# Regrouping the chunk-level W, U and state-update products of the delta rule into 64×64 PE tiles, with U spread over two PSUM banks

A Trainium2 kernel in raw Bass, reviewed for correctness before it was run.

## The reference

~~~python
import math
import jax
import jax.numpy as jnp
from jax import lax
import numpy as np
D_MODEL = 2048
BATCH = 1
SEQ = 256
DEPTH = 2
HEAD_DIM = 128
DN_HEADS = 6
DN_CONV = 4
DN_CHUNK = 64
POOL_WINDOWS = (2, 4, 8, 16)
POOL_GROUPS = 4
POOL_GROUP_DIM = 128
SWA_HEADS = 6
SWA_KV_HEADS = 2
SWA_WINDOW = 128
SWA_BLOCK = 128
ROPE_THETA = 10000.0
D_FF = 5632
FFN_CONV = 3
NORM_EPS = 1e-6
DN_W = DN_HEADS * HEAD_DIM
POOL_W = POOL_GROUPS * POOL_GROUP_DIM
SWA_W = SWA_HEADS * HEAD_DIM
SWA_KV_W = SWA_KV_HEADS * HEAD_DIM
MIX_W = DN_W + POOL_W + SWA_W
IN_SIZES = (3 * DN_W, DN_W, DN_HEADS, DN_HEADS, POOL_W, SWA_W, SWA_KV_W, SWA_KV_W)
IN_W = int(sum(IN_SIZES))
IN_OFFSETS = tuple(int(v) for v in np.cumsum(IN_SIZES)[:-1])
kernel_name = "hybrid_parallel_heads_deltanet_pool_swa"
def rms_norm(x, w):
    xf = x.astype(jnp.float32)
    y = xf * lax.rsqrt(jnp.mean(xf * xf, axis=-1, keepdims=True) + NORM_EPS)
    return (y * w.astype(jnp.float32)).astype(x.dtype)
def l2_norm(x):
    return x * lax.rsqrt(jnp.sum(x * x, axis=-1, keepdims=True) + NORM_EPS)
def causal_dwconv(x, w):
    K = w.shape[0]
    T = x.shape[1]
    xp = jnp.pad(x, ((0, 0), (K - 1, 0), (0, 0)))
    return sum(xp[:, k:k + T] * w[k] for k in range(K))
def rope(x, cos, sin):
    xf = x.astype(jnp.float32)
    x1, x2 = jnp.split(xf, 2, axis=-1)
    return jnp.concatenate([x1 * cos - x2 * sin, x2 * cos + x1 * sin], axis=-1).astype(x.dtype)
def unit_lower_inverse(lmat):
    C = lmat.shape[-1]
    eye = jnp.eye(C, dtype=jnp.float32)
    nil = -lmat
    inv = eye + nil
    powk = nil
    for _ in range(int(math.log2(C)) - 1):
        powk = jnp.matmul(powk, powk)
        inv = jnp.matmul(inv, eye + powk)
    return inv
def chunk_gated_delta_rule(q, k, v, g, beta):
    B, T, H, D = q.shape
    C = DN_CHUNK
    N = T // C
    q, k, v = (t.reshape(B, N, C, H, D) for t in (q, k, v))
    g = g.reshape(B, N, C, H)
    beta = beta.reshape(B, N, C, H)
    gc = jnp.cumsum(g, axis=2)
    gct = jnp.moveaxis(gc, 2, 3)
    idx = jnp.arange(C)
    causal = idx[:, None] >= idx[None, :]
    strict = idx[:, None] > idx[None, :]
    decay = jnp.exp(jnp.where(causal, gct[..., :, None] - gct[..., None, :], -jnp.inf))
    kb = k * beta[..., None]
    vb = v * beta[..., None]
    lmat = jnp.where(strict, jnp.einsum('bnihd,bnjhd->bnhij', kb, k) * decay, 0.0)
    tinv = unit_lower_inverse(lmat)
    eg = jnp.exp(gc)[..., None]
    u = jnp.einsum('bnhij,bnjhd->bnihd', tinv, vb)
    w = jnp.einsum('bnhij,bnjhd->bnihd', tinv, kb * eg)
    a_intra = jnp.einsum('bnihd,bnjhd->bnhij', q, k) * decay
    g_last = gc[:, :, -1:, :]
    q_dec = q * eg
    k_dec = k * jnp.exp(g_last - gc)[..., None]
    cdec = jnp.exp(g_last[:, :, 0, :])
    def step(S, xs):
        u_n, w_n, q_n, k_n, a_n, c_n = xs
        v_new = u_n - jnp.einsum('bchk,bhkv->bchv', w_n, S)
        o_n = jnp.einsum('bchk,bhkv->bchv', q_n, S) + jnp.einsum('bhij,bjhv->bihv', a_n, v_new)
        S = S * c_n[:, :, None, None] + jnp.einsum('bchk,bchv->bhkv', k_n, v_new)
        return S, o_n
    xs = tuple(jnp.moveaxis(t, 1, 0) for t in (u, w, q_dec, k_dec, a_intra, cdec))
    S0 = jnp.zeros((B, H, D, D), jnp.float32)
    _, o = lax.scan(step, S0, xs)
    return jnp.moveaxis(o, 0, 1).reshape(B, T, H, D)
def gated_deltanet(p_qkv, p_z, p_b, p_a, conv_w, a_log, dt_bias, norm_w):
    B, T, _ = p_qkv.shape
    f32 = jnp.float32
    qkv = jax.nn.silu(causal_dwconv(p_qkv, conv_w)).astype(f32)
    q, k, v = jnp.split(qkv, 3, axis=-1)
    shp = (B, T, DN_HEADS, HEAD_DIM)
    q = l2_norm(q.reshape(shp)) * (HEAD_DIM ** -0.5)
    k = l2_norm(k.reshape(shp))
    v = v.reshape(shp)
    beta = jax.nn.sigmoid(p_b.astype(f32))
    g = -jnp.exp(a_log.astype(f32)) * jax.nn.softplus(p_a.astype(f32) + dt_bias.astype(f32))
    o = chunk_gated_delta_rule(q, k, v, g, beta)
    o = rms_norm(o, norm_w) * jax.nn.silu(p_z.astype(f32).reshape(shp))
    return o.reshape(B, T, DN_W).astype(p_qkv.dtype)
def multiscale_pool(p_pool, pool_w, pool_scale):
    B, T, _ = p_pool.shape
    xg = p_pool.astype(jnp.float32).reshape(B, T, POOL_GROUPS, POOL_GROUP_DIM)
    cs = jnp.cumsum(xg, axis=1)
    t = jnp.arange(T)
    outs = []
    for gi, win in enumerate(POOL_WINDOWS):
        c = cs[:, :, gi]
        prev = jnp.pad(c, ((0, 0), (win, 0), (0, 0)))[:, :T]
        cnt = jnp.minimum(t + 1, win).astype(jnp.float32)
        outs.append((c - prev) / cnt[None, :, None] - xg[:, :, gi])
    y = jnp.stack(outs, axis=2)
    y = jnp.einsum('btgc,gcd->btgd', y, pool_w.astype(jnp.float32))
    return (y.reshape(B, T, POOL_W) * pool_scale.astype(jnp.float32)).astype(p_pool.dtype)
def band_blocks(t, blk):
    B, T = t.shape[:2]
    nb = T // blk
    tp = jnp.pad(t, ((0, 0), (blk, 0), (0, 0), (0, 0))).reshape(B, nb + 1, blk, *t.shape[2:])
    return jnp.concatenate([tp[:, :-1], tp[:, 1:]], axis=2)
def band_mask(nb, blk):
    ii = jnp.arange(blk)[:, None]
    jj = jnp.arange(2 * blk)[None, :]
    diff = blk + ii - jj
    in_win = (diff >= 0) & (diff < SWA_WINDOW)
    blk_idx = jnp.arange(nb)[:, None, None]
    return in_win[None] & ((blk_idx > 0) | (jj >= blk)[None])
def swa_sink_attention(p_q, p_k, p_v, sinks, cos, sin):
    B, T, _ = p_q.shape
    G = SWA_HEADS // SWA_KV_HEADS
    bq = SWA_BLOCK
    nb = T // bq
    q = rope(p_q.reshape(B, T, SWA_HEADS, HEAD_DIM), cos, sin)
    k = rope(p_k.reshape(B, T, SWA_KV_HEADS, HEAD_DIM), cos, sin)
    v = p_v.reshape(B, T, SWA_KV_HEADS, HEAD_DIM)
    qb = q.reshape(B, nb, bq, SWA_KV_HEADS, G, HEAD_DIM)
    kb = band_blocks(k, bq)
    vb = band_blocks(v, bq)
    s = jnp.einsum('bnihgd,bnjhd->bnhgij', qb, kb, preferred_element_type=jnp.float32) * (HEAD_DIM ** -0.5)
    s = jnp.where(band_mask(nb, bq)[None, :, None, None], s, -jnp.inf)
    sink = jnp.broadcast_to(
        sinks.astype(jnp.float32).reshape(SWA_KV_HEADS, G)[None, None, :, :, None, None],
        s.shape[:-1] + (1,))
    p = jax.nn.softmax(jnp.concatenate([s, sink], axis=-1), axis=-1)[..., :-1]
    o = jnp.einsum('bnhgij,bnjhd->bnihgd', p.astype(v.dtype), vb)
    return o.reshape(B, T, SWA_W)
def conv_glu_ffn(h, w_up, conv_w, conv_b, w_down):
    u = causal_dwconv(h @ w_up, conv_w) + conv_b
    a, b = jnp.split(u, 2, axis=-1)
    return (jax.nn.silu(a) * b) @ w_down
def setup_inputs(seed: int = 0) -> dict:
    key = jax.random.key(seed)
    ks = jax.random.split(key, 24)
    f32 = jnp.float32
    def nrm(k, shape, scale):
        return jax.random.normal(k, shape, f32) * scale
    def gain(k, shape):
        return 1.0 + 0.02 * jax.random.normal(k, shape, f32)
    x = jax.random.normal(ks[0], (BATCH, SEQ, D_MODEL), f32)
    offs = jax.random.randint(ks[1], (BATCH, 1), 0, 1024)
    positions = (offs + jnp.arange(SEQ)[None, :]).astype(jnp.int32)
    dt = jnp.exp(jax.random.uniform(ks[2], (DEPTH, DN_HEADS), f32, math.log(1e-3), math.log(1e-1)))
    return {
        "x": x,
        "positions": positions,
        "norm_mix_pre": gain(ks[3], (DEPTH, D_MODEL)),
        "w_in": nrm(ks[4], (DEPTH, D_MODEL, IN_W), D_MODEL ** -0.5),
        "dn_conv_w": nrm(ks[5], (DEPTH, DN_CONV, 3 * DN_W), DN_CONV ** -0.5),
        "dn_a_log": jnp.log(jax.random.uniform(ks[6], (DEPTH, DN_HEADS), f32, 1.0, 16.0)),
        "dn_dt_bias": dt + jnp.log(-jnp.expm1(-dt)),
        "dn_norm_w": gain(ks[7], (DEPTH, HEAD_DIM)),
        "pool_w": nrm(ks[8], (DEPTH, POOL_GROUPS, POOL_GROUP_DIM, POOL_GROUP_DIM), POOL_GROUP_DIM ** -0.5),
        "pool_scale": gain(ks[9], (DEPTH, POOL_W)),
        "swa_sinks": nrm(ks[10], (DEPTH, SWA_HEADS), 1.0),
        "w_out": nrm(ks[11], (DEPTH, MIX_W, D_MODEL), MIX_W ** -0.5),
        "norm_mix_post": gain(ks[12], (DEPTH, D_MODEL)),
        "norm_ffn_pre": gain(ks[13], (DEPTH, D_MODEL)),
        "ffn_w_up": nrm(ks[14], (DEPTH, D_MODEL, 2 * D_FF), D_MODEL ** -0.5),
        "ffn_conv_w": nrm(ks[15], (DEPTH, FFN_CONV, 2 * D_FF), FFN_CONV ** -0.5),
        "ffn_conv_b": nrm(ks[16], (DEPTH, 2 * D_FF), 0.01),
        "ffn_w_down": nrm(ks[17], (DEPTH, D_FF, D_MODEL), D_FF ** -0.5),
        "norm_ffn_post": gain(ks[18], (DEPTH, D_MODEL)),
    }
def reference(x, positions, norm_mix_pre, w_in, dn_conv_w, dn_a_log, dn_dt_bias, dn_norm_w,
              pool_w, pool_scale, swa_sinks, w_out, norm_mix_post, norm_ffn_pre,
              ffn_w_up, ffn_conv_w, ffn_conv_b, ffn_w_down, norm_ffn_post):
    inv_freq = 1.0 / (ROPE_THETA ** (jnp.arange(0, HEAD_DIM, 2, dtype=jnp.float32) / HEAD_DIM))
    ang = positions.astype(jnp.float32)[..., None] * inv_freq
    cos = jnp.cos(ang)[:, :, None, :]
    sin = jnp.sin(ang)[:, :, None, :]
    for l in range(DEPTH):
        h = rms_norm(x, norm_mix_pre[l])
        p = h @ w_in[l]
        dn_qkv, dn_z, dn_b, dn_a, p_pool, sq, sk, sv = jnp.split(p, IN_OFFSETS, axis=-1)
        y_dn = gated_deltanet(dn_qkv, dn_z, dn_b, dn_a, dn_conv_w[l], dn_a_log[l], dn_dt_bias[l], dn_norm_w[l])
        y_pool = multiscale_pool(p_pool, pool_w[l], pool_scale[l])
        y_swa = swa_sink_attention(sq, sk, sv, swa_sinks[l], cos, sin)
        mix = jnp.concatenate([y_dn, y_pool, y_swa], axis=-1) @ w_out[l]
        x = x + rms_norm(mix, norm_mix_post[l])
        h = rms_norm(x, norm_ffn_pre[l])
        f = conv_glu_ffn(h, ffn_w_up[l], ffn_conv_w[l], ffn_conv_b[l], ffn_w_down[l])
        x = x + rms_norm(f, norm_ffn_post[l])
    return x
_drawn_inputs = setup_inputs
def setup_inputs(seed=0):
    import zlib
    import numpy as np
    out = dict(_drawn_inputs(seed))
    spreads = {}
    factors = {'dn_norm_w': 3.948, 'pool_scale': 3.342, 'ffn_conv_b': 4.825, 'norm_ffn_post': 3.385}
    for name, (base, spread) in spreads.items():
        noise = np.random.default_rng([zlib.crc32(name.encode()), seed]).standard_normal(out[name].shape)
        drawn = base * np.exp(spread * noise) if base else spread * noise
        out[name] = jnp.asarray(drawn.astype(out[name].dtype))
    for name, factor in factors.items():
        out[name] = (out[name] * factor).astype(out[name].dtype)
    return out
~~~

## The kernel before

This version passed the check below.

Parts that the change does not touch are left out, as marked.

~~~python
from contextlib import ExitStack
import concourse.bass as bass
import itertools
import numpy as np
from concourse import mybir
F32 = mybir.dt.float32
F32R = mybir.dt.float32r
I32 = mybir.dt.int32
ALU = mybir.AluOpType
ACT = mybir.ActivationFunctionType
AX = mybir.AxisListType
P = 128
D = 2048
T = 256
TT = T // P
KT = D // P
DEPTH = 2
HD = 128
DN_H = 6
DN_TILES = 3 * DN_H
DN_TAPS = 4
CH = 64
NG = 3
WINDOWS = (2, 4, 8, 16)
NPOOL = 4
SWA_H, SWA_KV = 6, 2
REP = SWA_H // SWA_KV
FF = 5632
FT = FF // P
FFN_TAPS = 3
EPS = 1e-6
QSCALE = HD ** -0.5
MAGIC = 12582912.0
COL_Z = 3 * DN_H * HD
COL_BA = COL_Z + DN_H * HD
COL_POOL = COL_BA + 2 * DN_H
COL_SQ = COL_POOL + NPOOL * P
COL_SK = COL_SQ + SWA_H * HD
COL_SV = COL_SK + SWA_KV * HD
NBA = 2 * DN_H
N2 = 2 * NBA
GW_ALL = KT * NBA
GW_BOTH = KT * N2 + P - N2
N_IN, N_OUT, N_UP, N_DOWN = 20, KT // 2, 2 * FT // 2, FT // 2
P_IN, P_OUT, P_UP, P_DOWN = 0, N_IN, N_IN + N_OUT, N_IN + N_OUT + N_UP
PAIRS = P_DOWN + N_DOWN
N_TILES = 2 * (N_IN - 2)
SUBS = 4 * PAIRS
HEAD = [(COL_SK, 40), (COL_SV, 42), (COL_SQ, 0), (COL_SQ + 256, 2), (COL_SQ + 512, 4)]
P_GROUP, P_POOL = 6, 18
T_SQ, T_POOL, T_DN, T_QKV, T_Z, T_SK, T_SV = 0, 6, 10, 16, 34, 40, 42
OUT_TILES = [T_SQ, T_SQ + 2, T_SQ + 4, T_DN, T_DN + 2, T_POOL, T_POOL + 2, T_DN + 4]
OUT_ROWS = [10, 12, 14, 0, 2, 6, 8, 4]
EARLY = 5
SOON = 3
N_SOON = EARLY + SOON
OUT_SUBS = ([("c2", x) for x in range(EARLY)] + [("c3", x) for x in range(SOON)]
            + [(kind, x) for x in range(EARLY) for kind in (("k0", "k1") if x < SOON else ("k0", "k1", "c3"))]
            + [(kind, x) for x in range(EARLY, 8) for kind in ("k0", "k1", "c2", "c3")])
LAST = ((0, 0), (0, 1), (0, 2), (1, 0), (1, 1), (0, 3), (1, 2), (1, 3))
X_REST = {12: 5, 14: 6, 16: 7}
X_FREE = [2, 2, 2, 2, 3]
X_ACT = {6: 0, 7: 1, 8: 2, 9: 3, 10: 4}
X_DVE = {5: 0, 6: 1, 7: 2, 8: 3, 9: 4}
BANKS = (((2, 3, 0, 4), (6, 7, 1, 5)), ((1, 5, 0, 2), (6, 7, 3, 4)))
TURNED = tuple([(a, 0), (b, 0)] + [(bank, n) for bank in rest for n in range(2)]
               for a, b, rest in ((1, 0, (5, 6, 7, 3, 4, 6, 7)), (0, 4, (3, 6, 7, 1, 5, 6, 7))))
ALL_PLACES = {n: n for n in range(16)}
FILL_SWA = dict(scores=8, turned=4, out=4)
FILL_FULL = dict(turned=8, normed=2, products=2, n_turned=1, residual=(1, 1, 1, 1, 1), step=(1, 1, 1, 1, 2), uw=2,
                 states=(0.5, 0.5, 0.5, 0.5), steps=(0.5, 0.5, 0.5), out=2.5, end=0)
FILL_LAST = dict(turned=7, normed=2, products=2, n_turned=1, residual=(1, 1, 1, 1, 1), step=(1, 1, 1, 1, 1), uw=2,
                 states=(0.5, 0.5, 0.5, 0.5), steps=(0.5, 0.5, 0.5), out=2.5, end=2)
HALVES_SWA = {1: (0, 0), 3: (0, 1), 5: (1, 0), 7: (1, 1)}
HALVES_FULL = {1: (0, 0), 2: (0, 1), 5: (1, 0), 7: (1, 1), 9: (2, 0), 11: (2, 1), 13: (3, 0), 15: (3, 1)}
HALVES_LAST = {1: (0, 0), 3: (0, 1), 6: (1, 0), 7: (1, 1)}
SUMS_SWA = {3: (0, 1), 5: (1, 0), 7: (1, 1)}
SUMS_FULL = {1: (0, 0), 2: (0, 1), 5: (1, 0), 6: (1, 1), 8: (2, 0), 11: (3, 0), 15: (3, 1)}
SUMS_LAST = {1: (0, 0), 5: (1, 0)}
FEW_LATER = {0: 0, 1: 1, 2: 2, 4: 3, 5: 4, 7: 5, 8: 6, 9: 7, 10: 8, 11: 9, 12: 10, 14: 11, 15: 12}
FEW_PLACES = {0: 0, 1: 1, 2: 2, 4: 3, 6: 4, 8: 5, 9: 6, 10: 7, 11: 8, 12: 9, 13: 10, 14: 11, 15: 12}
R_PRE, R_FFN, R_DNC, R_PS = 0, KT, 2 * KT, 2 * KT + DN_TAPS * DN_TILES
R_DNW = R_PS + NPOOL
R_ONE = R_DNW + 1
R_FC = R_ONE
R_FB = R_FC + FFN_TAPS * 2 * FT
R_ALL = R_FB + 2 * FT
FROWS = R_ALL - R_ONE
C_ID, C_TWO = 0, P
C_U, C_LS, C_BD = P + NBA, 2 * P + NBA, 3 * P + NBA
C_SWA = 4 * P + NBA
C_UP = C_LS + CH
C_COR = C_SWA + 3 * P
C_INVF = C_COR + NPOOL * 16
C_SGN = C_INVF + 1
C_IDP = C_SGN + 1
C_ALL = C_IDP + CH
# ... lines 98 to 119 left out
def trunk(nc, a, out):
    with ExitStack() as ctx:
        def sb(name, shape, dt=F32):
            return ctx.enter_context(nc.sbuf_tensor(name, shape, dt))
        used = {}
        def sem(name):
            if name not in used:
                used[name] = ctx.enter_context(nc.semaphore(name))
# ... lines 128 to 154 left out
        mhalf = sb("mhalf", [P, 16])
        inv_rms = sb("inv_rms", [P, T])
        scaled = sb("scaled", [P, 2, 2, T])
        gate_half = scaled[:, 0, 0, :]
        ps = ctx.enter_context(nc.psum_tensor("ps", [P, 8, 512], F32))
        ident = const[:, C_ID:C_ID + P]
        two_rows = const[:, C_TWO:C_U]
        upper = const[:, C_U:C_U + P]
        lower_p, upper_p, ident_p = (const[:, c0:c0 + CH] for c0 in (C_LS, C_UP, C_IDP))
        block = const[:, C_BD:C_BD + P]
        inv_pair = inv_rms[:].unsqueeze(1).broadcast_to([P, 2, T])
        h_tok = scr[:, 0:8, :].rearrange("p a (b n) -> p (a b n)", b=1).rearrange("p (t d) -> p t d", t=TT)
        w_post = scr[:, 8:12, :]
        squares = scr[:, 12:16, :]
        y_ab = scr[:, 16:18, :].rearrange("p a (b n) -> p a b n", b=2)
        half = scr[:, 0:2, :].rearrange("p a (b n) -> p a b n", b=2)
        summed = scr[:, 2:4, :].rearrange("p a (b n) -> p a b n", b=2)
        (q_s, k_s, v_s, z_s, attn, _, _, kbeg, kdec, vb, pw, resid, u_m, e1, e2, vs, gb, eg_row) = (
            scr[:, i, :] for i in range(18))
        inv, o_m, low_m = v_s, e1, e1
        inv_far = v_s[:, 4 * CH:6 * CH]
        v_new, state = vs[:, 0:256], vs[:, 256:512]
        wq = scr[:, 5:7, :].rearrange("p a (m n) -> p (a m) n", m=2).rearrange("p m (c n) -> p m c n", c=4)
        w_of, qd_of = wq[:, :, 0:4:3, :], wq[:, :, 1:3, :]
        RESID_BANKS, STEP_BANKS, W_BANKS = (2, 3), (5, 6), (7, 2)
        def packed(ap):
            return ap[:, 0:4 * CH].rearrange("p (m n) -> p m n", m=4)
        def chunk(ap, c):
            return packed(ap)[CH * c:CH * (c + 1)]
        def by_half(ap):
            return ap[:, 0:4 * CH].rearrange("p (t n) -> p t n", t=2)
        def two_banks(banks):
            return ps[:, banks[0]:banks[1] + 1, 0:2 * CH]
        def four_times(mask):
            return mask.unsqueeze(1).broadcast_to([P, 4, CH])
        def places(i, c):
            n = (5 - 2 * c) * CH
            flat_scr = scr[:, :, :].rearrange("p a n -> p (a n)")[:, i * 512 + CH * c:i * 512 + CH * c + 2 * n]
            return flat_scr.rearrange("p (h b n) -> p h b n", h=2, n=CH)[:, :, 0:3:2, :]
        def halves(ap):
            return ap.rearrange("p (m c n) -> p m c n", m=4, c=2)
        def state_bank(c):
            return 2 if c else 6
        rope_x, roped = scr[:, 0:2, :].rearrange("p a (b n) -> p (a b) n", n=T), scr[:, 2:4, :].rearrange("p a (b n) -> p (a b) n", n=T)
        v_tok = scr[:, 5, 0:T]
        prob, prob_t = scr[:, 6:9, 0:3 * P], scr[:, 9:12, 0:3 * P]
        rows1 = act_t[:, T_DN, :].rearrange("p (l n) -> p l n", l=DEPTH)
        rows2 = act_t[:, T_DN + 1:T_DN + 4, :].rearrange("p a n -> p (a n)").rearrange("p (l b n) -> p l b n", l=DEPTH, b=3)
        flat = act_t[:, T_QKV:T_Z, :].rearrange("p a n -> p (a n)")
        win = [flat[:, i * NPOOL * (T + 16):(i + 1) * NPOOL * (T + 16)].rearrange("p (g n) -> p g n", g=NPOOL)
               for i in range(2)]
        def mats(ap):
            return ap.rearrange("p (m n) -> p m n", m=4)
        def over(vec4):
# ... lines 209 to 221 left out
        def at(l):
            return slice(l, l + 1)
        def own(q, s):
            return 4 if s == 0 and q in (1, P_UP) else s
# ... lines 226 to 240 left out
        def raw_part(l, q, s):
# ... lines 242 to 245 left out
            return raw[:, slot(l, q), n * 1024:(n + 1) * 1024]
        def hold(eng, s, value):
            eng.wait_ge(s, value)
            eng.sem_inc(sem("passed"), 1)
# ... lines 250 to 254 left out
        GATE_BANK, RMS_BANK = 2, 6
# ... lines 256 to 268 left out
        A_PAIRS = N_IN + N_UP
# ... lines 270 to 286 left out
        def swa_act(act, l, kv, more, last, begin):
            v = l * SWA_KV + kv + 1
            act.wait_ge(sem("v_turned"), v)
            act.activation(v_tok, ps[:, 2, 0:T], ACT.Copy).then_inc(sem("v_tok_ready"), 1)
            more(0)
            begin(-1)
# ... lines 293 to 301 left out
            for i in range(REP):
                ins = act.activation(prob_t[:, i, :], ps[:, 5 + i, 0:3 * P], ACT.Copy)
            ins.then_inc(sem("prob_t_ready"), 1)
            more(4)
# ... lines 306 to 309 left out
        def pool_act(act, l):
            act.wait_ge(sem("pool_mixed"), l + 1)
            for g in range(NPOOL):
                ins = act.activation(act_t[:, T_POOL + g, :], ps[:, 3 + 3 * (g // 2), (g % 2) * T:(g % 2 + 1) * T],
                                     ACT.Copy, scale=par_all[:, l, R_PS + g:R_PS + g + 1])
            ins.then_inc(sem("pool_out"), 1)
        def silu_qkv(act, l, g, ahead=0, parts=(0, 1, 2)):
            bufs = ((0, T_QKV), (1, T_QKV + DN_H), (2, T_QKV + 2 * DN_H))
            hold(act, sem("dn_tapped"), l * 9 + 3 * g + (3 * ahead + parts[-1] + 1))
            for dst, t0 in (bufs[i] for i in parts):
                two = act_t[:, bass.ds(2 * g + (2 * ahead + t0), 2), :].rearrange("p a (t c n) -> p a t c n", t=2, c=2)
                act.activation(places(dst, 0), two[:, :, :, 0, :], ACT.Silu)
                act.activation(places(dst, 1), two[:, :, :, 1, :], ACT.Silu).then_inc(sem("dn_silued"), 1)
        def delta_act(act, l, g, more, begin, ahead, last=False):
# ... lines 324 to 327 left out
            for c in range(2):
                act.activation(halves(e1)[:, :, 1 - c, :], halves(q_s)[:, :, c, :],
                               ACT.Square).then_inc(sem("q_squared"), 1)
            act.wait_ge(sem("delta_out"), v)
            hold(act, sem("evacuated"), l * A_PAIRS + 4 * g + (P_GROUP + 4 + 2))
            act.activation(z_s, act_t[:, bass.ds(2 * g + T_Z, 2), :].rearrange("p a n -> p (a n)"),
                           ACT.Silu).then_inc(sem("dn_silued"), 1)
# ... lines 335 to 337 left out
            for m in range(4):
                ins = act.activation(mats(kdec)[:, m, :], mats(ps[:, 3, :])[:, m, :], ACT.Copy,
                                     scale=gate_g[:, 4, m:m + 1])
            ins.then_inc(sem("kdec_made"), 1)
            more(1, 2)
            act.wait_ge(sem("decay_arg"), v)
            act.activation(packed(e1), packed(e1), ACT.Exp, scale=-1.0)
            act.activation(packed(e2), packed(e2), ACT.Exp).then_inc(sem("decayed"), 1)
            act.activation(eg_row, ps[:, 2, :], ACT.Exp).then_inc(sem("eg_spread"), 1)
            more(3, 4)
            more(5)
            for k in range(5):
                act.wait_ge(sem("inv_ready"), 6 * v - 5 + k)
                for c in range(2):
                    act.activation(inv_far[CH * (1 - c):CH * (2 - c)], by_half(inv)[CH * c:CH * (c + 1), 1], ACT.Copy)
                act.wait_ge(sem("residual"), 5 * v - 4 + k)
                act.activation(by_half(resid), two_banks(RESID_BANKS), ACT.Copy).then_inc(sem("resid_copied"), 1)
                if k == 0:
                    begin(0)
                more(6 + k)
            begin(1)
            more(11)
            act.wait_ge(sem("w_done"), v)
            for c in range(2):
                ins = act.activation(w_of[:, :, c, :], halves(ps[:, W_BANKS[c], :])[:, :, c, :], ACT.Copy)
            ins.then_inc(sem("w_copied"), 1)
            act.wait_ge(sem("uw_done"), v)
            act.activation(u_m, ps[:, 5, :], ACT.Copy).then_inc(sem("u_copied"), 1)
            if not last:
                act.preload_act_table_set("silu_and_others")
            act.wait_ge(sem("attn_ready"), v)
            ahead((0, 1))
            begin(2)
            more(12, 13)
            ahead((2,))
            act.wait_ge(sem("o_done"), v)
            for c in range(2):
                r = slice(CH * (1 - c), CH * (2 - c))
                act.activation(e2[r, :], ps[r, state_bank(c), :], ACT.Square).then_inc(sem("o_squared"), 1)
            for c in range(2):
                r = slice(CH * (1 - c), CH * (2 - c))
                act.activation(o_m[r, :], ps[r, state_bank(c), :], ACT.Copy).then_inc(sem("o_copied"), 1)
            more(14, 15)
        def gate_x_dve(dve, l):
            dve.drain()
            dve.tensor_tensor(gtmp[:, 0], ba[:, :, DN_H:NBA].rearrange("p t h -> p h t"),
                              heads_all[:, l, 1, :].unsqueeze(2).broadcast_to([P, DN_H, TT]), ALU.add)
            dve.drain().then_inc(sem("gate_x"), 1)
        def gates_dve(dve, l):
            dve.wait_ge(sem("gate_abs"), l + 1)
            dve.tensor_scalar(gtmp[:, 0], gtmp[:, 0], 0.0, None, ALU.max)
            dve.wait_ge(sem("gate_ln"), l + 1)
# ... lines 390 to 404 left out
        def rope_dve(dve, l, kv):
# ... lines 406 to 408 left out
            for src, c0, n in ((q3, 0, 3), (k1, 3, 1)):
                for to, of in ((0, 64), (64, 0)):
                    dve.tensor_tensor(rope_x[to:to + 64, c0:c0 + n, :], src[of:of + 64],
                                      sin_t[of:of + 64, :].unsqueeze(1).broadcast_to([64, n, T]), ALU.mult)
                dve.tensor_tensor(roped[:, c0:c0 + n, :], src, cos_t[:].unsqueeze(1).broadcast_to([P, n, T]),
# ... lines 414 to 416 left out
        def swa_dve(dve, l, kv, more, sums, taps):
# ... lines 418 to 438 left out
            dve.drain()
            for b, sl in ((0, slice(0, P)), (1, slice(P, 3 * P))):
                n = P * (b + 1)
                dve.tensor_tensor(prob[:, :, sl], prob[:, :, sl],
# ... lines 443 to 455 left out
        def delta_dve(dve, l, g, more, sums, taps, windowed=None):
# ... lines 457 to 461 left out
            G, GC, BETA, EG, KD = (gate_g[:, i, :] for i in range(5))
            dve.tensor_copy(mats(gb), over(G)).then_inc(sem("g_spread"), 1)
            dve.wait_ge(sem("k_squared"), v)
            dve.tensor_reduce(vec[:, 1, :], mats(e2), AX.X, ALU.add)
            dve.tensor_tensor(vec[:, 6, :], BETA, EG, ALU.mult)
            dve.drain()
# ... lines 468 to 477 left out
            dve.wait_ge(sem("kdec_made"), v)
            dve.tensor_tensor(mats(kbeg), mats(ps[:, 3, :]), over(vec[:, 6, :]), ALU.mult)
            dve.wait_ge(sem("kv_turned"), 2 * v)
            dve.tensor_tensor(mats(vb), mats(ps[:, 4, :]), over(vec[:, 7, :]), ALU.mult)
            dve.drain().then_inc(sem("scaled"), 1)
            more(1)
            dve.wait_ge(sem("gc_rows"), v)
            for c in range(2):
                rows = slice(CH * c, CH * (c + 1))
                dve.tensor_tensor(chunk(gb, c), halves(ps[:, 2, :])[rows, :, c, :],
                                  GC[rows].unsqueeze(2).broadcast_to([CH, 4, CH]), ALU.subtract)
            dve.drain()
            dve.tensor_scalar(packed(e1), packed(gb), 0.0, None, ALU.max)
# ... lines 491 to 503 left out
            dve.wait_ge(sem("n_turned"), v)
            dve.tensor_tensor(packed(inv), packed(ps[:, 5, :]), four_times(ident_p),
                              ALU.add).then_inc(sem("inv_ready"), 1)
            if last:
# ... lines 508 to 510 left out
            dve.wait_ge(sem("eg_spread"), v)
            dve.tensor_tensor(qd_of, halves(q_s), halves(eg_row), ALU.mult)
            for k in range(5):
                more(4 + k)
                if 1 <= k < DN_TAPS:
                    taps(0, (k,))
                dve.wait_ge(sem("inv_product"), 5 * v - 4 + k)
                dve.scalar_tensor_tensor(by_half(inv), by_half(inv), 2.0, two_banks(STEP_BANKS), ALU.mult,
                                         ALU.subtract).then_inc(sem("inv_ready"), 1)
                dve.drain()
                if k == 0:
                    dve.drain()
                    dve.wait_ge(sem("qk_done"), v)
                    dve.tensor_tensor(packed(attn), packed(ps[:, 7, :]), packed(e2), ALU.mult).then_inc(sem("attn_ready"), 1)
                if last and k == 1:
                    sums(1, 1)
# ... lines 527 to 531 left out
            if not last:
                sums(2, 1)
            dve.wait_ge(sem("u_copied"), v)
            for n in range(4):
                t, c = n // 2, n % 2
                for h in range(2):
                    m, b = 2 * h + t, c ^ h
                    r = slice(CH * b, CH * (b + 1))
                    dve.wait_ge(sem("ws_done"), 8 * v - 7 + 2 * n + h)
                    dve.tensor_tensor(v_new[r, h * P:(h + 1) * P], mats(u_m)[r, m, :],
                                      mats(ps[r, state_bank(b), :])[:, m, :],
                                      ALU.subtract).then_inc(sem("v_new_ready"), 1)
                if last and n == 0:
# ... lines 545 to 549 left out
                if n < 3:
                    for h in range(2):
                        dve.wait_ge(sem("state_add"), 6 * v - 5 + 2 * n + h)
                        sh = state[:, h * P:(h + 1) * P]
                        dve.scalar_tensor_tensor(sh, sh, gate_g[:, 5 + (c ^ h), 2 * h + t:2 * h + t + 1],
# ... lines 555 to 560 left out
            dve.wait_ge(sem("o_squared"), 2 * v)
            dve.tensor_reduce(vec[:, 8, :], mats(e2), AX.X, ALU.add)
            dve.drain()
            dve.scalar_tensor_tensor(vec[:, 8, :], vec[:, 8, :], 1.0 / HD, vec[:, 4, :], ALU.mult, ALU.add)
# ... lines 565 to 567 left out
            dve.wait_ge(sem("o_copied"), 2 * v)
            dve.tensor_tensor(mats(o_m), mats(o_m), over(vec[:, 9, :]), ALU.mult).then_inc(sem("o_ready"), 1)
            more(*((14, 15) if last else (13, 14, 15)))
            dve.wait_ge(sem("o_turned"), v + 1)
# ... lines 572 to 586 left out
        def swa_pe(pe, l, kv, more):
# ... lines 588 to 600 left out
            if kv == 0:
                hold(pe, sem("gate_exp"), l + 1)
            pe.wait_ge(sem("p_ready"), v)
            for i in range(REP):
# ... lines 605 to 610 left out
            for i in range(REP):
                bank, c = 6 + i // 2, (i % 2) * T
                pt = prob_t[:, i, :]
                pe.matmul(ps[:, bank, c:c + P], v_tok[:, 0:P], pt[:, 0:P], start=i != 1, stop=True,
                          skip_group_check=True)
                pe.matmul(ps[:, bank, c + P:c + T], v_tok[:, 0:P], pt[:, P:2 * P], start=False, stop=False,
                          skip_group_check=True)
                ins = pe.matmul(ps[:, bank, c + P:c + T], v_tok[:, P:T], pt[:, 2 * P:3 * P], start=False,
                                stop=True, skip_group_check=True)
            ins.then_inc(sem("pv_done"), 1)
            more(FILL_SWA["out"])
        def pool_pe(pe, l):
            pe.wait_ge(sem("pooled"), l + 1)
            pe.wait_ge(sem("pool_w_in"), 16 * (l + 1))
            for g in range(NPOOL):
                ins = pe.matmul(ps[:, 3 + 3 * (g // 2), (g % 2) * T:(g % 2 + 1) * T], pool_w[:, g, :],
                                win[(g + 1) % 2][:, g, 16:], start=True, stop=True)
            ins.then_inc(sem("pool_mixed"), 1)
        def delta_pe(pe, l, g, more, fill, tail=None, begin=False):
            def four(bank, w, r):
                w, r = mats(w), mats(r)
                for m in range(4):
                    ins = pe.matmul(ps[:, bank, m * P:(m + 1) * P], w[:, m, :], r[:, m, :], start=True, stop=True)
                return ins
            def diagonal(bank, w, r):
                for m in range(4):
                    for c in range(2):
                        cols = slice(m * P + CH * c, m * P + CH * (c + 1))
                        ins = pe.matmul(chunk(ps[:, bank, :], c)[:, m, :], w[:, cols], r[:, cols], start=m == 0,
                                        stop=True, skip_group_check=True)
                return ins
            def by_chunk(banks, w, r):
                for m in range(4):
                    for c in range(2):
                        ins = pe.matmul(halves(ps[:, banks[c], :])[:, m, c, :], mats(w)[CH * c:CH * (c + 1), m, :],
                                        chunk(r, c)[:, m, :], start=m == 0, stop=True, skip_group_check=True)
                return ins
            def rows(c):
                return slice(CH * c, CH * (c + 1))
            def residuals():
                for h in range(2):
                    for t in range(2):
                        for c in range(2):
                            m, to = 2 * t + h, rows(c ^ t)
                            ins = pe.matmul(ps[to, RESID_BANKS[t], CH * h:CH * (h + 1)], chunk(inv, c)[:, m, :],
                                            chunk(low_m, c)[:, m, :], start=h == 0, stop=True, skip_group_check=True)
                return ins
            def products():
                for h in range(2):
                    for t in range(2):
                        for c in range(2):
                            m, of = 2 * t + h, rows(c ^ t)
                            right = inv_far[of, CH * h:CH * (h + 1)] if t else chunk(inv, c)[:, m, :]
                            ins = pe.matmul(ps[rows(c), STEP_BANKS[t], CH * h:CH * (h + 1)], packed(resid)[of, m, :],
                                            right, start=h == 0, stop=True, skip_group_check=True)
                return ins
            def turn_chunks(bank, src):
                for m in range(4):
                    for c in range(2):
                        ins = pe.matmul(chunk(ps[:, bank, :], c)[:, m, :], chunk(src, c)[:, m, :],
                                        ident_p[CH * c:CH * (c + 1)], start=m == 0, stop=True, skip_group_check=True)
                return ins
            def turn(bank, src):
                for m in range(4):
                    ins = pe.transpose(ps[:, bank, m * P:(m + 1) * P], mats(src)[:, m, :], ident)
                return ins
            v = l * NG + g + 1
# ... lines 678 to 687 left out
            for m in range(4):
                pe.matmul(ps[:, 2, m * P:(m + 1) * P], mats(gb)[:, m, :], upper, start=True, stop=True)
            for m in range(4):
                for c in range(2):
                    ins = pe.matmul(ps[CH * c:CH * (c + 1), 5, m:m + 1], halves(e1)[:, m, c, :], mhalf[:, 0:1],
                                    start=m == 0, stop=True, skip_group_check=True)
            ins.then_inc(sem("gc_rows"), 1)
            diagonal(6, k_s, k_s).then_inc(sem("kk_done"), 1)
            pe.wait_ge(sem("delta_out"), v)
            diagonal(7, k_s, q_s).then_inc(sem("qk_done"), 1)
            more(fill["normed"])
            more(fill["products"])
            pe.wait_ge(sem("eg_spread"), v)
            hold(pe, sem("n_ready"), v)
            turn_chunks(5, pw).then_inc(sem("n_turned"), 1)
            more(fill["n_turned"])
            for k in range(5):
                hold(pe, sem("inv_ready"), 6 * v - 5 + k)
                residuals().then_inc(sem("residual"), 1)
                more(fill["residual"][k])
                hold(pe, sem("resid_copied"), 5 * v - 4 + k)
                products().then_inc(sem("inv_product"), 1)
                more(fill["step"][k])
            pe.wait_ge(sem("inv_ready"), 6 * v)
            pe.wait_ge(sem("attn_ready"), v)
            by_chunk(W_BANKS, kbeg, inv).then_inc(sem("w_done"), 1)
            for m in range(4):
                for c in range(2):
                    r = slice(CH * c, CH * (c + 1))
                    ins = pe.matmul(ps[r, 5, m * P:(m + 1) * P], chunk(inv, c)[:, m, :], vb[r, m * P:(m + 1) * P],
                                    start=m == 0, stop=True, skip_group_check=True)
            ins.then_inc(sem("uw_done"), 1)
            more(fill["uw"])
            pe.wait_ge(sem("w_copied"), v)
            for n in range(4):
                t, c = n // 2, n % 2
                def rows_of(h):
                    return slice(CH * (c ^ h), CH * ((c ^ h) + 1))
                for h in range(2):
                    m, b = 2 * h + t, c ^ h
                    pe.wait_ge(sem("state_ready"), 8 * v - 7 + 2 * n + h)
                    pe.matmul(ps[:, state_bank(b), m * P:(m + 1) * P],
                              wq[:, m, 2 * b:2 * b + 2, :].rearrange("p c n -> p (c n)"),
                              state[:, h * P:(h + 1) * P], start=True, stop=False,
                              skip_group_check=True).then_inc(sem("ws_done"), 1)
                more(fill["states"][n])
                hold(pe, sem("v_new_ready"), 8 * v - 7 + 2 * n + 1)
                if n < 3:
                    for h in range(2):
                        m = 2 * h + t
                        pe.matmul(ps[:, 3 + 4 * h, 0:P], kdec[rows_of(h), m * P:(m + 1) * P],
                                  v_new[rows_of(h), h * P:(h + 1) * P],
                                  start=True, stop=True).then_inc(sem("state_add"), 1)
                for h in range(2):
                    m, b = 2 * h + t, c ^ h
                    ins = pe.matmul(ps[rows_of(1 - h), state_bank(b), m * P:(m + 1) * P], packed(attn)[rows_of(h), m, :],
                                    v_new[rows_of(h), h * P:(h + 1) * P], start=False, stop=True,
                                    skip_group_check=True)
                if n == 3:
                    ins.then_inc(sem("o_done"), 1)
                if n < 3:
                    more(fill["steps"][n])
            more(fill["out"])
            pe.wait_ge(sem("o_copied"), 2 * v)
            if tail is None:
                turn_kv(v + 1)
            else:
                tail()
            pe.wait_ge(sem("o_ready"), v)
            turn(7, o_m).then_inc(sem("o_turned"), 1)
            more(fill["end"])
        def param_loads(l):
            dnc = a["dn_conv_w"].rearrange("l k (r c) -> l (k r) c", c=P)
            fc = a["ffn_conv_w"].rearrange("l k (r c) -> l (k r) c", c=P)
            fb = a["ffn_conv_b"].rearrange("l (r c) -> l r c", c=P)
            first = [(rows1[r:r + n, l, :], v[l]) for r, n, v in (
                (R_PRE, KT, a["norm_mix_pre"].rearrange("l (r c) -> l r c", c=P)),
                (R_FFN, KT, a["norm_ffn_pre"].rearrange("l (r c) -> l r c", c=P)),
# ... lines 766 to 771 left out
            rest += [(heads_all[:, l, i, :], a[name][at(l), :].broadcast_to([P, DN_H]))
                     for i, name in enumerate(("dn_a_log", "dn_dt_bias", "swa_sinks"))]
            return first, rest
        @blk.sync
        def _(sp):
# ... lines 777 to 801 left out
            for l in range(DEPTH):
# ... lines 803 to 825 left out
                for u in range(4 * N_OUT):
                    q, p, kind, xp = out_sub(u)
                    if p == 0:
                        sp.wait_ge(lo_done, l * SUBS + (4 * q + 4))
                    row, to = OUT_ROWS[xp], raw[:, slot(l, q), p * 1024:(p + 1) * 1024]
                    if kind[0] == "k":
                        row += int(kind[1])
                        sp.dma_start(to, w_out[l, :, row, 0:1024]).then_inc(landed[slot(l, q)], 16)
                    else:
                        c = int(kind[1]) * 512
                        sp.dma_start(to.rearrange("p (k n) -> p k n", k=2),
                                     w_out[l, :, row:row + 2, c:c + 512]).then_inc(landed[slot(l, q)], 16)
                sp.wait_ge(sem("mixed"), l + 2)
# ... lines 839 to 854 left out
        def _(pool):
# ... lines 856 to 864 left out
            def windows(l):
                hold(pool, sem("evacuated"), l * A_PAIRS + (N_IN + 2))
                hold(pool, sem("uw_done"), NG * l + NG)
                pool.memset(win[0][:, :, 0:16], 0.0)
                pool.memset(win[1][:, :, 0:16], 0.0)
# ... lines 870 to 894 left out
        def _(act):
# ... lines 896 to 898 left out
            def hi_part(l, q, j, s):
                if s == 0:
                    act.wait_ge(landed[slot(l, q)], landed_by(l, q, j))
                if own(q, s) < 4:
                    act.wait_ge(sub_used, l * SUBS + 8 * j + (s + 1 if q == 1 else s + 5 if q == 2 else 4 * q + s + 1))
                act.activation(weight_part(w_hi, q, s), raw_part(l, q, s), ACT.Copy).then_inc(hi_done, 1)
            def tile_half(l, q, j, i):
                act.wait_ge(sub_used, sub_count(l, q, j) - 2 * (1 - i))
                if q >= P_GROUP:
                    act.wait_ge(sem("tile_out"), tile_count(l, q, j, i) - 1)
                act.activation(tile_halves(q, i), ps[:, i, T:2 * T], ACT.Copy).then_inc(sem("tile_half"), 1)
            def x_squares(l, f, t, c):
                wait_x(act, l, f, t, c)
# ... lines 912 to 915 left out
            def gate_hi(l):
                act.wait_ge(sem("gates_in"), 16 * l)
                act.activation(gw_hi, gw_k, ACT.Copy).then_inc(hi_done, 4)
            def pre_norm(l, f, col, blocks=range(8), sums=True):
                later = {1: (0, 0), 2: (0, 1), 3: (0, 2), 4: (0, 3), 5: (1, 0), 6: (1, 1)}
# ... lines 921 to 953 left out
            def x_hi(l, q, j, k, subs=None):
                act.wait_ge(sub_used, l * SUBS + 8 * j + (4 * q if subs is None else subs + 4))
                act.activation(h_hi[:, 2 * (q % 2):2 * (q % 2) + 2, :], act_t[:, bass.ds(k, 2), :],
                               ACT.Copy).then_inc(sem("x_hi_done"), 1)
            def out_x_hi(l, xp):
                act.activation(h_hi[:, 2 * xp:2 * xp + 2, :], act_t[:, OUT_TILES[xp]:OUT_TILES[xp] + 2, :],
                               ACT.Copy).then_inc(sem("x_hi_done"), 1)
            def form_b(l, base, n):
                with act.Fori(0, n // 2 - 1) as j:
# ... lines 963 to 969 left out
            for l in range(DEPTH):
                if l == 0:
                    for s in range(4):
# ... lines 973 to 976 left out
                        act.activation(w_hi[:, own(1, s), :], raw[:, 1, s * 1024:(s + 1) * 1024],
                                       ACT.Copy).then_inc(hi_done, 1)
                        if s == 0:
                            act.wait_ge(sem("par_ready"), 1)
                        pre_norm(l, 0, R_PRE, (2 * s, 2 * s + 1), False)
                    act.wait_ge(sem("first_gw"), 16)
                    act.activation(gw_hi, gw_k, ACT.Copy).then_inc(sem("first_gw_hi"), 1)
                    for t in range(TT):
                        for c in range(4):
# ... lines 986 to 988 left out
                for q in range(2, P_GROUP + 1):
# ... lines 990 to 993 left out
                    if q == 2:
                        act.wait_ge(sub_used, sub_count(l, 0))
                        act.activation(gate_half[0:N2, :], ps[0:N2, GATE_BANK, T:2 * T],
                                       ACT.Copy).then_inc(sem("gate_half"), 1)
                    if l == 0 and q == 3:
                        act.wait_ge(sem("angle_ready"), 1)
# ... lines 1000 to 1060 left out
                def ffn_half(l, j, ab):
                    act.wait_ge(sub_used, sub_count(l, P_UP + ab, j))
                    act.activation(half[:, ab], up_pair(ab, T), ACT.Copy).then_inc(sem("half_out"), 1)
                def silu(l, j):
                    act.wait_ge(sem("gate_tapped"), l * (FT // 2) + j + 1)
# ... lines 1066 to 1091 left out
        def _(dve):
# ... lines 1093 to 1249 left out
            for l in range(DEPTH):
                if l == 0:
                    lo_part(l, 1, 0, 0)
                    norm_in(l, 0, lambda s: lo_part(l, 1, 0, s))
                def rows(q):
                    return ps[:, q % 2, :].rearrange("p (a n) -> p a n", a=2)
                def copy_out(q, tile, j=0):
# ... lines 1257 to 1427 left out
        def _(pe):
# ... lines 1429 to 1556 left out
            def gate_turn(l):
# ... lines 1558 to 1564 left out
                ins.then_inc(sem("gates_turned"), 1)
            def pair_b(l, q, j, m, f, first):
                pe.wait_ge(sem("x_lo_done"), l * (N_OUT + N_DOWN) + f * N_OUT + 2 * j + (m + 1))
                for s in range(4):
# ... lines 1569 to 1660 left out
            for l in range(DEPTH):
# ... lines 1662 to 1664 left out
                for q in range(2, P_GROUP):
# ... lines 1666 to 1670 left out
                    if q == 4:
                        gates_pe(pe, l)
                def more_of(q, j, halves):
                    left = iter(range(2 * halves))
                    def more(count):
# ... lines 1676 to 1703 left out
N_FIRST, N_REST = 5, 7
LATE_PARAMS = 16 * (N_FIRST + DEPTH * N_REST)
TWO_PI = (6.28125, 0.0019354820251464844, -1.7484555314695172e-07)
PI_IN = 3.1415925
_INS = ["x", "positions", "norm_mix_pre", "w_in", "dn_conv_w", "dn_a_log", "dn_dt_bias", "dn_norm_w", "pool_w",
        "pool_scale", "swa_sinks", "w_out", "norm_mix_post", "norm_ffn_pre", "ffn_w_up", "ffn_conv_w",
        "ffn_conv_b", "ffn_w_down", "norm_ffn_post"]
def kernel(**inputs):
# ... lines 1712 to 1715 left out
    for name in _INS:
        v = np.ascontiguousarray(inputs[name])
        arrays["in_" + name] = v
        aps[name] = nc.dram_tensor("in_" + name, v.shape, mybir.dt.from_np(v.dtype), kind="ExternalInput").ap()
    arrays["in_consts"] = constants()
    aps["consts"] = nc.dram_tensor("in_consts", (P, C_ALL), F32, kind="ExternalInput").ap()
    out = nc.dram_tensor("out_x", (1, T, D), F32, kind="ExternalOutput").ap()
# ... lines 1723 to 1726 left out
~~~

## The change

The change puts the delta rule's W, U and state-update products into 64×64 pieces that sit on different row and column groups of the PE array, so neighbouring matmuls can run side by side. W and the state update are split by output partition half. U is spread over banks 5 and 4, with the second pair of matrices written to the opposite partition half, and ScalarE puts the halves back in place while copying U to SBUF. The wait for `attn_ready` becomes a `hold`, as before the other tiled product groups.

~~~diff
--- before.py
+++ after.py
@@ -175,9 +175,9 @@
         inv_far = v_s[:, 4 * CH:6 * CH]
         v_new, state = vs[:, 0:256], vs[:, 256:512]
         wq = scr[:, 5:7, :].rearrange("p a (m n) -> p (a m) n", m=2).rearrange("p m (c n) -> p m c n", c=4)
         w_of, qd_of = wq[:, :, 0:4:3, :], wq[:, :, 1:3, :]
-        RESID_BANKS, STEP_BANKS, W_BANKS = (2, 3), (5, 6), (7, 2)
+        RESID_BANKS, STEP_BANKS, W_BANKS, U_BANKS = (2, 3), (5, 6), (7, 2), (5, 4)
         def packed(ap):
             return ap[:, 0:4 * CH].rearrange("p (m n) -> p m n", m=4)
         def chunk(ap, c):
             return packed(ap)[CH * c:CH * (c + 1)]
@@ -361,9 +361,13 @@
             for c in range(2):
                 ins = act.activation(w_of[:, :, c, :], halves(ps[:, W_BANKS[c], :])[:, :, c, :], ACT.Copy)
             ins.then_inc(sem("w_copied"), 1)
             act.wait_ge(sem("uw_done"), v)
-            act.activation(u_m, ps[:, 5, :], ACT.Copy).then_inc(sem("u_copied"), 1)
+            act.activation(u_m[:, 0:2 * P], ps[:, U_BANKS[0], 0:2 * P], ACT.Copy)
+            for c in range(2):
+                ins = act.activation(u_m[CH * c:CH * (c + 1), 2 * P:4 * P],
+                                     ps[CH * (1 - c):CH * (2 - c), U_BANKS[1], 0:2 * P], ACT.Copy)
+            ins.then_inc(sem("u_copied"), 1)
             if not last:
                 act.preload_act_table_set("silu_and_others")
             act.wait_ge(sem("attn_ready"), v)
             ahead((0, 1))
@@ -640,10 +644,11 @@
                                         stop=True, skip_group_check=True)
                 return ins
             def by_chunk(banks, w, r):
                 for m in range(4):
-                    for c in range(2):
-                        ins = pe.matmul(halves(ps[:, banks[c], :])[:, m, c, :], mats(w)[CH * c:CH * (c + 1), m, :],
+                    for c, side in ((0, 0), (1, 1), (0, 1), (1, 0)):
+                        to = slice(CH * side, CH * (side + 1))
+                        ins = pe.matmul(halves(ps[to, banks[c], :])[:, m, c, :], mats(w)[CH * c:CH * (c + 1), m, to],
                                         chunk(r, c)[:, m, :], start=m == 0, stop=True, skip_group_check=True)
                 return ins
             def rows(c):
                 return slice(CH * c, CH * (c + 1))
@@ -708,15 +713,17 @@
                 hold(pe, sem("resid_copied"), 5 * v - 4 + k)
                 products().then_inc(sem("inv_product"), 1)
                 more(fill["step"][k])
             pe.wait_ge(sem("inv_ready"), 6 * v)
-            pe.wait_ge(sem("attn_ready"), v)
+            hold(pe, sem("attn_ready"), v)
             by_chunk(W_BANKS, kbeg, inv).then_inc(sem("w_done"), 1)
-            for m in range(4):
-                for c in range(2):
-                    r = slice(CH * c, CH * (c + 1))
-                    ins = pe.matmul(ps[r, 5, m * P:(m + 1) * P], chunk(inv, c)[:, m, :], vb[r, m * P:(m + 1) * P],
-                                    start=m == 0, stop=True, skip_group_check=True)
+            for h in range(2):
+                for t in range(2):
+                    for c in range(2):
+                        m, to = 2 * t + h, rows(c ^ t)
+                        ins = pe.matmul(ps[to, U_BANKS[t], h * P:(h + 1) * P], chunk(inv, c)[:, m, :],
+                                        vb[rows(c), m * P:(m + 1) * P], start=h == 0, stop=True,
+                                        skip_group_check=True)
             ins.then_inc(sem("uw_done"), 1)
             more(fill["uw"])
             pe.wait_ge(sem("w_copied"), v)
             for n in range(4):
@@ -732,13 +739,15 @@
                               skip_group_check=True).then_inc(sem("ws_done"), 1)
                 more(fill["states"][n])
                 hold(pe, sem("v_new_ready"), 8 * v - 7 + 2 * n + 1)
                 if n < 3:
-                    for h in range(2):
-                        m = 2 * h + t
-                        pe.matmul(ps[:, 3 + 4 * h, 0:P], kdec[rows_of(h), m * P:(m + 1) * P],
-                                  v_new[rows_of(h), h * P:(h + 1) * P],
-                                  start=True, stop=True).then_inc(sem("state_add"), 1)
+                    for h, side in ((0, 0), (1, 1), (0, 1), (1, 0)):
+                        to, first = CH * side, (2 * h + t) * P + CH * side
+                        ins = pe.matmul(ps[to:to + CH, 3 + 4 * h, 0:P], kdec[rows_of(h), first:first + CH],
+                                        v_new[rows_of(h), h * P:(h + 1) * P], start=True, stop=True,
+                                        skip_group_check=True)
+                        if h != side:
+                            ins.then_inc(sem("state_add"), 1)
                 for h in range(2):
                     m, b = 2 * h + t, c ^ h
                     ins = pe.matmul(ps[rows_of(1 - h), state_bank(b), m * P:(m + 1) * P], packed(attn)[rows_of(h), m, :],
                                     v_new[rows_of(h), h * P:(h + 1) * P], start=False, stop=True,
~~~

## The check

The check is the build for the chip, then a run in the instruction-level simulator with its race detector on. The run must end, and the outputs must be finite and agree with the reference within bounds. The ways it can end:

A. it passes
B. a data race: two accesses to the same memory (SBUF, PSUM or DRAM) that nothing orders, a PSUM bank conflict among them
C. a semaphore race: a wait that different increments can meet, or an increment or clear that is not ordered with a wait and can change what the wait sees
D. deadlock or hang: instructions wait on each other for ever, whether the build finds the cycle, the simulator stops, or the run times out
E. NaN or inf turns up in an output or on the way
F. wrong values: finite, but they differ from the reference by more than the check allows
G. a read of memory that was never written or still holds another tile's data, or an access out of bounds
H. the build refuses the kernel: no space, an operand or instruction that the hardware rules do not allow, or a check of the builder such as low-precision accumulation
I. the chip stops the program with an error

## The review, before the run

**Bank 4 as a new home for half of U (least trusted).**
- Its earlier content is the transposed v. DVE reads that for `vb`, then runs `dve.drain().then_inc(sem("scaled"), 1)`. The PE waits for `inv_ready` at 6v, which DVE raises later in its own order, so the read is over before U is written.
- ScalarE reads bank 4 after `uw_done` and then raises `u_copied`. DVE waits for that before its first subtraction, and the PE holds on `v_new_ready` at n = 0. Every PE write after that hold is therefore ordered behind the read.
- `turn_kv(v + 1)` and `tail()` come after `o_copied`, later still.
- In the last group, `BANKS[0]` places output column block c3 in banks 4 and 5. `FILL_LAST` sums to 32: 16 for the two pool pairs, and 16 for the eight early output subs at 2 each. The five c2 subs (banks 0 and 1) occupy 16 to 26, so c3 starts at 26.
- The fill stands at 24 after `uw` and 24.5 at the n = 0 hold. It reaches 26 only after the n = 1 step, so c3 falls behind the hold. The dispatcher itself is not shown; the count comes from the constants. Bank 5 already needed the same ordering.

**U layout.**
- m = 2t + h goes to bank `U_BANKS[t]`, columns h·128, rows c^t.
- For t = 0, the straight copy of bank 5, columns 0:256, gives m = 0, 1.
- For t = 1, chunk c sits at rows 1−c, and the copy reads `ps[CH * (1 - c):CH * (2 - c), U_BANKS[1], 0:2 * P]` into rows c, columns 256:512.
- All 128 rows and 256 columns of both banks are written, so nothing stale is read. The `inv_far` copies already shift partitions this way.

**Written-bits.**
- For U, `start=h == 0` clears each bank and row half once. The h = 1 columns then find clear bits and overwrite.
- For W, `start=m == 0` is issued for both sides of both banks, so all four quadrants of banks 7 and 2 are cleared.
- Each state-update piece uses `start=True` on its own 64 partitions.

**Row tiles against banks.** The Trainium skill's PSUM page warns of two row tiles writing one bank and quadrant. Here W uses row tile c only in `banks[c]`. In U each bank half has one row tile. In the state update, tile c^h writes only bank 3 + 4h. No overlap.

**W indexing.** `to` selects the output partitions and the matching columns of `kbeg`. The contraction rows and `inv` are unchanged. ScalarE still waits for `w_done`, raised by the last matmul.

**State update.**
- `first = (2 * h + t) * P + CH * side` selects the kdec columns that become output rows `to`.
- Issue order is (0,0), (1,1), (0,1), (1,0), with increments on the last two. The first follows both halves of h = 0 and the second both halves of h = 1.
- That gives 2 per n and 6 per group, matching DVE's `6 * v - 5 + 2 * n + h`. The skill's TensorE page says matmuls complete in program order; `residuals()` already relies on one final increment.
- While DVE reads bank 3, the remaining piece writes bank 7. Reuse at the next n waits for both `state_ready` counts, which follow DVE's update.

**Banks 7 and 2.** Bank 7 held the qk product, and `attn_ready` covers its reader. `w_copied` covers W before bank 7 takes the state update and bank 2 takes the state product.

**The `hold`.** It waits for the same value, then increments `passed`, which no shown line waits on. `attn_ready` is raised at DVE's k = 0, long before, so no cycle arises.

**Shapes and numerics.** The 64×64 operands start at partitions 0 or 64, as in `diagonal` and `residuals`. The sums keep their contraction length, so values do not change. `rows`, `U_BANKS` and `ins` are in scope.

Chances: A 90%, B 4%, C 1%, D 1%, E 0.5%, F 2%, G 0.5%, H 1%, I 0%.
Forecast: A.

## The result

The version passed the check.

## An earlier try

An earlier version of this change failed with a data race:

~~~text
PsumBankConflict: PSUM bank conflict (core 0): PE WRITE(ps) and the earlier Activation READ(ps) both use PSUM bank 6, partitions 0-31, and nothing orders them: the earlier instruction is Activation instruction #185 and engine PE is only synchronized with Activation instructions through #182. Two engines may not access one 2048-byte PSUM bank within the same 32-partition quadrant at the same time, reads included and whether or not their bytes overlap (here partitions 0-63 on Activation and 0-127 on PE): the bank is one single-ported RAM per partition and the hardware does not arbitrate. On trn2 the NEFF runs to completion and NRT reports TRAINIUM_NC_ERROR_TYPE_PSUM_COLLISION (NRT_EXEC_COMPLETED_WITH_ERR, code 1004), a colliding read can return corrupted data and a colliding Activation or DVE write is mostly dropped; measured for every pairing of a PE write, an Activation read or write and a DVE read or write in one block, clean across quadrants and across banks. Order the two with a semaphore wait, or put them on different banks. (neuron-cc's scheduler fences such pairs, in a pass concourse does not run; Tile serializes the accesses to each PSUM bank.)
[cut]
~~~

From that version to this one:

~~~diff
--- before.py
+++ after.py
@@ -170,19 +170,19 @@
         half = scr[:, 0:2, :].rearrange("p a (b n) -> p a b n", b=2)
         summed = scr[:, 2:4, :].rearrange("p a (b n) -> p a b n", b=2)
         (q_s, k_s, v_s, z_s, attn, _, _, kbeg, kdec, vb, pw, resid, u_m, e1, e2, vs, gb, eg_row) = (
             scr[:, i, :] for i in range(18))
         inv, o_m, low_m = v_s, e1, e1
         inv_far = v_s[:, 4 * CH:6 * CH]
         v_new, state = vs[:, 0:256], vs[:, 256:512]
         wq = scr[:, 5:7, :].rearrange("p a (m n) -> p (a m) n", m=2).rearrange("p m (c n) -> p m c n", c=4)
         w_of, qd_of = wq[:, :, 0:4:3, :], wq[:, :, 1:3, :]
-        RESID_BANKS, STEP_BANKS, W_BANKS, U_BANKS = (2, 3), (5, 6), (7, 2), (5, 6)
+        RESID_BANKS, STEP_BANKS, W_BANKS, U_BANKS = (2, 3), (5, 6), (7, 2), (5, 4)
         def packed(ap):
             return ap[:, 0:4 * CH].rearrange("p (m n) -> p m n", m=4)
         def chunk(ap, c):
             return packed(ap)[CH * c:CH * (c + 1)]
         def by_half(ap):
             return ap[:, 0:4 * CH].rearrange("p (t n) -> p t n", t=2)
         def two_banks(banks):
             return ps[:, banks[0]:banks[1] + 1, 0:2 * CH]
         def four_times(mask):
~~~

## Which parts matter

Each of these was run through the same check:

- the change without its part at lines 365 to 365 (from `act.activation(u_m, ps[:, 5, :], ACT.Copy).then_inc(sem("u_copied"), 1`) of the kernel before: gave wrong values ("output 0 (1, 256, 2048): relative error 7.071e-01 (under 2e-2 is asked for); farthest at (0, 213, 1881): 9.659201622009277 for -9.212076187133789")
- the change without its part at lines 712 to 718 (from `pe.wait_ge(sem("attn_ready"), v)`) of the kernel before: gave wrong values ("output 0 (1, 256, 2048): relative error 6.557e-01 (under 2e-2 is asked for); farthest at (0, 132, 470): 7.344095230102539 for -10.928034782409668")
- the change without its part at lines 736 to 740 (from `for h in range(2):`) of the kernel before: passed the check

## Why

**The second U bank.** This choice separates the passing version from the earlier try. With `U_BANKS` at `(5, 6)`, the check reported a PE write of bank 6, partitions 0-127, against an Activation read of partitions 0-63. The PE was synchronized with Activation only through #182, and the read was #185.

The printed code offers a matching pair. On the PE, `pe.wait_ge(sem("w_copied"), v)` is followed by the first state products. At n = 0 and h = 0, t = c = b = 0, so the product goes to `state_bank(0)`, which is bank 6, on all 128 partitions. On ScalarE, the U copies come after the increment of `w_copied`, and they are first announced by `u_copied`. In the lines shown the PE does not wait for `u_copied` itself, and the first PE wait that lies behind it is `hold(pe, sem("v_new_ready"), ...)` at n = 0, through DVE.

Between those two waits the PE is free to write banks 6 and 2 while ScalarE is still reading U. Counted from the last W copy, the third Activation instruction is the c = 1 copy of the second U bank, which reads partitions 0-63. That fits #182 and #185, but the match is an inference.

**Why bank 4 holds.** The first state products do not touch bank 4.
- Its old content, the turned v, is read by DVE for `vb`. DVE raises the last `inv_ready` of the group later in its own order, and the PE waits for `pe.wait_ge(sem("inv_ready"), 6 * v)` before it writes U.
- `turn_kv(v + 1)`, or `tail()` in the last group, comes after `o_copied`. ScalarE raises that after its U copies.
- In the last group, the review's count puts the c3 output blocks, on banks 4 and 5, behind the n = 0 hold. The dispatcher is among the omitted lines, so the check's pass is the stronger evidence here.

**U's layout is a contract between two engines.** The PE puts m = 2t + h into bank `U_BANKS[t]`, rows c ^ t. ScalarE copies bank 5 straight and takes bank 4 with its halves exchanged. The two runs with one side left out show the contract:
- With the old single copy of `ps[:, 5, :]`, columns 256:512 of `u_m` came from bank 5, where the new PE code puts no U. The values were wrong (7.071e-01).
- With the old PE group, m = 2, 3 stayed in bank 5 while ScalarE read bank 4, which, as far as the printed lines show, still held turned v. The values were wrong (6.557e-01).

**Written-bits.** U now uses `start=h == 0`. Each bank and row half gets one clearing matmul, and the h = 1 columns then overwrite. Keeping the old `start=m == 0` would have cleared only bank 5, because bank 4 holds m = 2 and 3. In `by_chunk`, `start=m == 0` is issued once for each of the four bank halves.

**State update.** The increments sit on the pieces (0, 1) and (1, 0), each the second half of its h. That gives two per n and six per group, as DVE's `6 * v - 5 + 2 * n + h` expects. Moving them to the pieces with h equal to side would let DVE read a half not yet written (not run). The kernel also passed with this part left out, so correctness does not depend on the split.

**Not settled.** `by_chunk` was not run without its change. The `hold` on `attn_ready` was taken out only together with the U group, so its own effect is unknown.

## On a chip

The split puts matmuls of different row tiles next to each other, and the Trainium skill's PSUM page says that two row tiles writing one bank and quadrant at the same time collide on trn2. By the code each bank half gets one row tile within one set of products (W, U, or the state update of one n), but no message shown tells whether the simulator tests PE writes against each other. Nothing shown measures on a chip how far these tiles overlap.

## The review in hindsight

The review forecast a pass, and it did pass. The deciding step was to take bank 4 as the riskiest place and follow it from the `vb` read to `inv_ready`, then from `u_copied` to the PE's hold on `v_new_ready`. The earlier try confirms that the bank choice was where the danger lay.

One real gap: "Every PE write after that hold is therefore ordered behind the read" closes only the far side of the hold. Outside the fill, the review did not list what the PE writes between raising `uw_done` and the hold, namely the n = 0 state products on banks 6 and 2. That list is what shows why bank 4 works and bank 6 does not. For the fill it counted only the last group and gave no word on the groups that use `FILL_FULL`.

The layout trace (m to bank, rows c ^ t, the exchanged copy) was right, and the two runs with one side of U left out failed in the way it implies. The count of `state_add` was right too.

## What to carry to other kernels

When a matmul result moves to another PSUM bank, find the first wait of the PE that really lies behind the reader's copy, and list every PE write between the result's last matmul and that wait. None may fall in the new bank on a 32-partition quadrant that the copy reads, even if a neighbouring copy by the same engine was already awaited. When the placement of a result changes, change the producer's and the reader's index maps together, and check that each bank and quadrant still gets a clearing start before its other columns are written, and no further one while a sum there is still open.
